# A change to a kernel

A Trainium2 kernel in raw Bass. Each change is traced through the code before it is run; then its result is given, and at the end why.

## The inputs

From the reference program:

~~~python
D_MODEL = 1024
BATCH = 1
SEQ = 256
DEPTH = 2
GRID_W = 64
CTX_LEN = 256
EPS = 1e-6
N_MOD = 6
MLA_HEADS = 4
Q_LORA = 256
KV_LORA = 128
QK_NOPE = 64
QK_ROPE = 32
V_HEAD = 64
MLA_WIDTH = MLA_HEADS * V_HEAD
MLA_SCALE = (QK_NOPE + QK_ROPE) ** -0.5
ROPE_THETA = 10000.0
Q_BLOCK = 128
SC_WIDTH = 256
SC_KERNEL = 3
SSD_HEADS = 8
SSD_HEAD_DIM = 64
SSD_WIDTH = SSD_HEADS * SSD_HEAD_DIM
SSD_GROUPS = 2
SSD_STATE = 64
SSD_CONV = 3
SSD_CHUNK = 128
SSD_GN = SSD_GROUPS * SSD_STATE
SSD_XBC = SSD_WIDTH + 2 * SSD_GN
D_MIX = MLA_WIDTH + SC_WIDTH + SSD_WIDTH
IN_MLA = Q_LORA + KV_LORA + QK_ROPE
IN_SC = 3 * SC_WIDTH
IN_SSD = SSD_WIDTH + SSD_XBC + 2 * SSD_HEADS
D_IN = IN_MLA + IN_SC + IN_SSD
D_FF = 4 * D_MODEL
HEAD_DIM = 64
PLE_DIM = 256
BLOCK = 128
N_MIXERS = 3
LN_EPS = 1e-5
DEEPNORM_ALPHA = (2 * DEPTH) ** 0.25
DEEPNORM_BETA = (8 * DEPTH) ** -0.25
A_GROUPS = ((128, 1), (512, 4), (2048, 16))
A_HEADS = D_MODEL // HEAD_DIM
A_WIDTH = A_HEADS * HEAD_DIM
def setup_inputs(seed=0):
    out = dict(first_inputs(seed))
    for name, value in second_inputs(seed + 1).items():
        if name != "x":
            out[name + "_2"] = value
    return out
def setup_inputs(seed=0):
    import zlib
    import numpy as np
    out = dict(_drawn_inputs(seed))
    spreads = {}
    factors = {'ctx': 4.209,
     'mla_q_norm': 8.0,
     'w_uq': 3.072,
     'mla_kv_norm': 8.0,
     'ssd_conv_b': 8.0,
     'ssd_d': 30.777,
     'b_sinks_2': 8.0,
     'ssd_a_log': 7.032,
     'ssd_dt_bias': 2.987,
     'ssd_norm': 3.229}
    for name, (base, spread) in spreads.items():
        noise = np.random.default_rng([zlib.crc32(name.encode()), seed]).standard_normal(out[name].shape)
        drawn = base * np.exp(spread * noise) if base else spread * noise
        out[name] = jnp.asarray(drawn.astype(out[name].dtype))
    for name, factor in factors.items():
        out[name] = (out[name] * factor).astype(out[name].dtype)
    return out
~~~

## The kernel

This version passes the check below. Parts that the changes do not touch are left out, as marked.

~~~python
import math
import numpy as np
import concourse.bass as bass
from concourse import mybir
F32 = mybir.dt.float32
F32R = mybir.dt.float32r
ALU = mybir.AluOpType
ACT = mybir.ActivationFunctionType
AX = mybir.AxisListType
P = 128
D = 1024
KC = D // P
SEQ = 256
T = 2 * SEQ
CTX = (0, SEQ)
X = (SEQ, T)
ALL = (0, T)
LAYERS = 2
EPS = 1e-6
LN_EPS = 1e-5
ALPHA = (2 * LAYERS) ** 0.25
MLA_HEADS, NOPE, ROPE, VH = 4, 64, 32, 64
QK = NOPE + ROPE
MLA_SCALE = QK ** -0.5
Q_LORA, KV_LORA = 256, 128
SSD_HEADS, STATE = 8, 64
CHUNKS = T // P
D_FF = 4 * D
COL_KV, COL_GB, COL_GC, COL_VAL, COL_Z, COL_XBC, COL_DT = 256, 416, 672, 928, 1184, 1696, 2464
D_IN = 2480
NEG = -1e30
HEAD = 64
HEADS = 16
# ... lines 34 to 39 stand in the diff
for _name, _n in (("b_mod", 48), ("g_pre_mix", 8), ("g_post_mix", 8), ("g_pre_ffn", 8), ("g_post_ffn", 8),
                  ("ssd_norm", 4), ("mla_q_norm", 2), ("mla_kv_norm", 1), ("sc_conv_w", 6), ("ssd_conv_w", 18),
                  ("ssd_conv_b", 6)):
    VEC[_name] = (_at, _n)
    _at += _n
VEC_ROWS = _at
# ... lines 46 to 52 stand in the diff
    freq = 1.0 / (np.float32(10000.0) ** (np.arange(0, HEAD, 2, dtype=np.float32) / np.float32(HEAD)))
    ang = (np.arange(SEQ, dtype=np.float32)[None, :] * freq.astype(np.float32)[:, None]).astype(np.float32)
    sign = np.where((i % HEAD) < HEAD // 2, -1.0, 1.0)[:, None]
    out["rope"] = np.stack([np.cos(ang)[i % 32], np.sin(ang)[i % 32] * sign], 1).astype(np.float32)
    half = ROPE // 2
    inv = np.float32(10000.0) ** (-np.arange(0, half, 2, dtype=np.float32) / np.float32(half))
    t = np.arange(SEQ)
    a_r = ((t // 64).astype(np.float32)[None, :] * inv[:, None]).astype(np.float32)
    a_c = ((t % 64).astype(np.float32)[None, :] * inv[:, None]).astype(np.float32)
    ang = np.concatenate([a_r, a_r, a_c, a_c], 0)
    sgn = np.where((np.arange(32) // 8) % 2 == 0, -1.0, 1.0)[:, None]
    axial = np.zeros((P, 2, SEQ), np.float32)
    axial[64:96, 0] = np.cos(ang)
    axial[64:96, 1] = np.sin(ang) * sgn
    out["axial"] = axial
    s, u = i[:, None], i[None, :]
    out["tri"] = np.stack([(s <= u), (s >= u)], 1).astype(np.float32)
    out["tri_neg"] = np.stack([np.where(s <= u, 0, NEG), np.where(s >= u, 0, NEG)], 1).astype(np.float32)
    last = np.zeros((P, 2, P), np.float32)
    last[P - 1, 0] = 1
    last[0, 1] = 1
    out["last"] = last
    sel = np.zeros((48, 16, P), np.float32)
    for h in range(16):
# ... lines 77 to 106 left out
class Waits:
    def __init__(self, engine):
        self.engine, self.reached = engine, {}
    def wait_ge(self, signal, value):
        if value > self.reached.get(signal.name, 0):
            self.reached[signal.name] = value
            self.engine.wait_ge(signal.sem, value)
class Unit:
    def __init__(self, kind, loads, n, key, id, blocks, x, t=None):
        self.kind, self.loads, self.n, self.key, self.id = kind, loads, n, key, id
        self.blocks, self.x, self.t = blocks, x, t
        self.first_half_done = False
def build(nc, A, out, counts):
    signals = {}
    def signal(name):
        signals[name] = Signal(name, nc.alloc_semaphore(name), None if counts is None else counts[name])
# ... lines 123 to 274 left out
    def region(start, items):
        made = []
        for name, shape, *dt in items:
            made.append(at(name, shape, start, *dt))
            start += size(shape)
        assert start <= end, (items[-1][0], start, end)
# ... lines 281 to 297 left out
    modT = [place(f"modT{i}", [P, 48, 2]) for i in range(LAYERS)]
# ... lines 299 to 303 left out
    dt_bias = place("dt_bias_sb", [P, LAYERS, 16])
    a_log = place("a_log_sb", [P, LAYERS, 16])
    d_skip = place("d_skip_sb", [P, LAYERS, 4])
    sinks = place("sinks_sb", [P, HEADS])
# ... lines 308 to 314 left out
    (vrow,), _ = region(R5, [("vrow", [P, 3, P])])
# ... lines 316 to 335 left out
    (XP0, XP1, TP), o = region(o, [("XP0", [P, 2, 258]), ("XP1", [P, 2, 258]), ("TP", [P, 2, 2, 258])])
    (Sin, ST, XTK), o = region(U0, [("Sin", [P, 4, 512]), ("ST", [P, 4, 512]), ("XTK", [P, 4, 640])])
    CST = at("CST", [P, T], R5 + 10 * size([P, T]), F32R)
    (FH, FL), _ = region(R5, [("FH", [P, KC, T], F32R), ("FL", [P, KC, T], F32R)])
    (R320, R321, FQ0, FQ1), _ = region(R5 + 2 * size([P, KC, T]), [(n, [P, T]) for n in ("R320", "R321", "FQ0", "FQ1")])
    XP, CV, PR, PT = [XP0, XP1], [CV0, CV1], [PR0, PR1], [PT0, PT1]
    MM_, Ce, ec, Bd = [M0, M1], [Ce0, Ce1], [ec0, ec1], [Bd0, Bd1]
    XN, H32, SQ, R32, FQ = [XN0, XN1, XN2, XN3], [H320, H321], [SQ0, SQ1], [R320, R321], [FQ0, FQ1]
    (HA, LA_, YH, YL), o = region(R3, [("HA", [P, KC, SEQ], F32R), ("LA2", [P, KC, SEQ], F32R), ("YH", [P, KC, SEQ], F32R), ("YL", [P, KC, SEQ], F32R)])
    (mask_a, mask_b, ptok), o = region(o, [("mask_a_sb", [P, 1152]), ("mask_b_sb", [P, 384]), ("ptok", [P, 2, LAYERS, 256])])
    (SH0, SH1, RR0, RR1, YA0, YA1, A0), o = region(o, [(n, [P, SEQ]) for n in ("SH0", "SH1", "RR0", "RR1")] + [("YA0", [P, 2, SEQ]), ("YA1", [P, 2, SEQ]), ("APT", [P, 1152])])
    APT = A0
    (PH, PL_), _ = region(o, [("PH", [P, 2, SEQ], F32R), ("PLo", [P, 2, SEQ], F32R)])
    (AP0, AP1), o = region(o, [("AP0", [P, 1152]), ("AP1", [P, 1152])])
    (AZ0, AZ1), o = region(o, [("AZ0", [P, 2, SEQ]), ("AZ1", [P, 2, SEQ])])
    S0 = o
    (AQ0, AQ1, AK0, AK1, AV0, AV1), o = region(o, [(n, [P, 3, 2, SEQ]) for n in ("AQ0", "AQ1", "AK0", "AK1", "AV0", "AV1")])
    (V32, PJ, SQ8, YO0, YO1), _ = region(S0, [("V32", [P, KC, SEQ]), ("PJ", [P, KC, SEQ]), ("SQ8", [P, KC, SEQ])] + [(f"YO{i}", [P, D]) for i in (0, 1)])
    YO = [YO0, YO1]
    SH, RR, YA, AP_, AZ, AQ, AK, AV = [SH0, SH1], [RR0, RR1], [YA0, YA1], [AP0, AP1], [AZ0, AZ1], [AQ0, AQ1], [AK0, AK1], [AV0, AV1]
    banks = [nc.alloc_psum_tensor(f"bank{i}", [P, 512], F32).ap() for i in range(4)]
    wide = nc.alloc_psum_tensor("bank45", [P, 1024], F32).ap()
    banks += [wide[:, 0:512], wide[:, 512:1024]]
    banks += [nc.alloc_psum_tensor(f"bank{i}", [P, 512], F32).ap() for i in (6, 7)]
# ... lines 360 to 366 stand in the diff
    small_w_in = nc.alloc_semaphore("small_w_in")
    masks_in = nc.alloc_semaphore("masks_in")
    stored = nc.alloc_semaphore("stored")
    units, steps = [], []
    def fm(w, rows, col, n, blocks, kind, key, x, t, between=None):
        src = w[rows:rows + D, col:col + n].rearrange("(k p) n -> p k n", p=P)
        u = Unit(kind, [(0, 8 * n, src)], n, key, len(units), blocks, x, t)
        units.append(u)
        unit_steps(u, between)
    def unit_steps(u, between):
        if between:
            u.first_half_done = True
            steps.append(("first_half", u))
            between()
        steps.append(("unit", u))
    def proj_unit(i, part, between=None):
        pw = A["ple_w_proj_2"][i]
        loads = [(512 * h, 512, pw[:, 512 * part + 256 * h:512 * part + 256 * h + 256].rearrange("(k p) n -> p k n", p=P)) for h in (0, 1)]
        u = Unit("proj", loads, 256, (i, part), len(units), None, ("p2", i))
        units.append(u)
        unit_steps(u, between)
    def mod_units(l, a, b):
        for i in range(a, b):
            fm(A["w_mod"][l], 0, 256 * i, 256, [(0, 256)], "mod", (l, i), None, None)
    two = [(0, P), (P, P)]
    def w_in_units(l):
        t1 = ALL if l == 0 else X
        w, x = A["w_in"][l], ("h", l, "mix")
        fm(w, 0, COL_KV, 160, [(0, P), (P, 32)], "win", (l, "kv"), x, [ALL] * 2)
        fm(w, 0, 0, 256, two, "win", (l, "q"), x, [t1] * 2)
        fm(w, 0, COL_XBC + 512, 272, two + [(256, 16)], "win", (l, "bc"), x, [ALL] * 3)
        fm(w, 0, COL_XBC, 256, two, "win", (l, "xs0"), x, [ALL] * 2)
        steps.append(("mla_norm", l))
        fm(w, 0, COL_XBC + 256, 256, two, "win", (l, "xs1"), x, [ALL] * 2)
        steps.append(("ssd_dt", l))
        fm(w, 0, COL_GC, 256, two, "win", (l, "gc"), x, [t1] * 2)
        fm(w, 0, COL_VAL, 256, two, "win", (l, "val"), x, [t1] * 2)
        steps.append(("ssd_cs", l))
        fm(w, 0, COL_GB, 256, two, "win", (l, "gb"), x, [t1] * 2)
        fm(w, 0, COL_Z, 256, two, "win", (l, "z0"), x, [t1] * 2)
        steps.append(("short_conv", l))
        fm(w, 0, COL_Z + 256, 256, two, "win", (l, "z1"), x, [t1] * 2)
# ... lines 409 to 422 left out
    for l in range(LAYERS):
# ... lines 424 to 452 left out
        for i in range(4):
            fm(A["w_out"][l], 0, 256 * i, 256, two, "wout", (l, i), ("y", l), [t1] * 2)
# ... lines 455 to 460 left out
        for g in range(4):
            for i in range(4):
                fm(A["w_ff1"][l], 0, g * D + 256 * i, 256, two, "ff1", (l, g, i), ("h", l, "ffn"), [t1] * 2)
                filler(1, (l + 1, 8))
            for i in range(4):
                fm(A["w_ff2"][l], g * D, 256 * i, 256, two, "ff2", (l, g, i), ("f", l, g), [t1] * 2)
# ... lines 467 to 472 left out
    aw = A["a_w_in_2"][0]
# ... lines 474 to 480 left out
    for i in range(LAYERS):
        x = ("x2", i)
        if i == 0:
            for hq in range(4):
                us = [(3 * g * D + off + 256 * hq, "a" + what, g) for g in range(3) for what, off in (("q", 0), ("k", D))]
                us += [(9 * D + 256 * hq, "az", 0)] + [(3 * g * D + 2 * D + 256 * hq, "av", g) for g in range(3)]
                for n, (col, kind, g) in enumerate(us):
                    fm(aw, 0, col, 256, two, kind, (i, hq, g), x, seq2)
# ... lines 489 to 492 left out
        else:
            src = A["b_w_in_2"][0]
            fm(src, 0, D, 256, [(0, P), (P, P)], "bkv", (i, 0), x, seq2)
            for hq in range(4):
                fm(src, 0, 256 * hq, 256, two, "aq", (i, hq, 0), x, seq2, att2_step if hq > 0 else None)
                if hq > 0:
                    att2_step()
                fm(src, 0, D + 256 + 256 * hq, 256, two, "az", (i, hq, 0), x, seq2, att2_step)
# ... lines 501 to 504 left out
        for j in range(4):
            fm(A["a_w_out_2" if i == 0 else "b_w_out_2"][0], 0, 256 * j, 256, two, "out2", (i, j), ("y2", i), seq2,
# ... lines 507 to 512 left out
        for j in range(4):
            fm(A["ple_w_gate_2"][i], 0, 256 * j, 256, two, "gate", (i, j), ("g2", i), seq2)
    steps.append(("out",))
    slot_due = [0] * RAW_SLOTS
    for u in units:
        slot_due[u.id % RAW_SLOTS] += 16 * len(u.loads)
        u.raw_due = slot_due[u.id % RAW_SLOTS]
# ... lines 520 to 522 left out
    last_win = {u.key[0]: u.id for u in units if u.kind == "win"}
    mla_last = {l: (l, MLA_HEADS - 1, 1) for l in range(LAYERS)}
# ... lines 525 to 528 left out
    def half_size(u):
        return 2 * u.n if u.kind == "proj" else 4 * u.n
    def segs(t):
        return [(s, slice(SEQ * s, SEQ * s + SEQ)) for s in (0, 1) if t[0] <= SEQ * s < t[1]]
    def vec(l, name, j=0, n=None):
        a, m = VEC[name]
# ... lines 535 to 540 left out
    def t_of(l):
        return ALL if l == 0 else X
    def x_parts(u):
        kind = u.x[0]
        if kind in ("h", "y"):
            return HH, HL
        if kind == "f":
            return FH, FL
        if kind == "p2":
            return PH, PL_
        return parts2(kind, u.x[1])
    def parts2(kind, i):
        return (HA, LA_) if (kind == "y2") == (i == 1) else (YH, YL)
    block = nc.Block()
    ctx_block = block.__enter__()
    @ctx_block.sync
    def _(engine):
        sp = Waits(engine)
        def load(dst, src, s):
            nc.sync.dma_start(dst, src).then_inc(s, 16)
        for j in range(2):
            load(xtok[:, j, :], A["ctx"][0, j * P:(j + 1) * P, :], x_in)
            load(xtok[:, 2 + j, :], A["x"][0, j * P:(j + 1) * P, :], x_in)
        def constant_tables():
# ... lines 565 to 570 stand in the diff
        for u in units:
            if u.id == RAW_SLOTS:
                constant_tables()
                small_weights(0)
            if u.id >= RAW_SLOTS:
                sp.wait_ge(s_lo_ready, s_lo_ready.at(2 * (u.id - RAW_SLOTS) + 1))
            for off, width, src in u.loads:
                dst = raw[u.id % RAW_SLOTS][:, off:off + width].rearrange("p (k n) -> p k n", n=u.n)
                load(dst, src, raw_in[u.id % RAW_SLOTS])
# ... lines 580 to 586 stand in the diff
                for i in range(LAYERS):
                    load(ptok[:, :, i, :], A["p_2"][i, 0].rearrange("(a p) n -> p a n", p=P), masks_in)
        for j in range(2):
            sp.wait_ge(s_out_rows, s_out_rows.at((j, 1)))
            load(out[0, j * P:(j + 1) * P, :], YO[j], stored)
        engine.wait_ge(stored, 32)
    @ctx_block.tensor
    def _(engine):
        pe = Waits(engine)
        readers = [()] * 8
        def acquire(b, *read_by):
            for signal, key in readers[b]:
                pe.wait_ge(signal, signal.at(key))
            readers[b] = read_by
            return banks[b]
        gemm_turn = [0]
        def next_bank(tag, *read_by):
            gemm_turn[0] += 1
            bank_of[tag] = gemm_turn[0] % 3
            return acquire(gemm_turn[0] % 3, *read_by)
        def block_readers(u, bi):
            if u.kind == "win":
                return ((s_val if u.key[1] == "val" else s_u_out, u.key + (bi,)),)
            if u.kind in ("aq", "ak"):
# ... lines 611 to 613 left out
            signal = {"wout": s_y_copy, "ff1": s_relu, "ff2": s_f_add, "av": s_v2, "az": s_z2, "gate": s_sg, "out2": s_v32}[u.kind]
# ... lines 615 to 628 left out
        def unit(u, halves=(0, 1)):
            if u.kind == "mod":
                b = next_bank((u.id, 0), (s_mod_row, u.key))
                pe.wait_ge(s_cs, s_cs.at(0))
                for half in (0, 1):
                    s = (2 * u.id + half) % HALF_SLOTS
                    pe.wait_ge(s_lo_ready, s_lo_ready.at(2 * u.id + half))
# ... lines 636 to 640 left out
                    ins.then_inc(*s_gemm.tick(("half", 2 * u.id + half), ("blk", u.id, half)))
# ... lines 642 to 644 left out
            if u.kind == "proj":
                xh, xl = x_parts(u)
                for half in halves:
                    s = (2 * u.id + half) % HALF_SLOTS
                    pe.wait_ge(s_lo_ready, s_lo_ready.at(2 * u.id + half))
                    for j in range(2):
                        m = 4 * u.key[1] + 2 * half + j
                        b = next_bank((u.id, 2 * half + j), (s_pj, (u.key[0], m)))
# ... lines 653 to 656 left out
                        keys = [("blk", u.id, 2 * half + j)] + ([("half", 2 * u.id + half)] if j == 1 else [])
# ... lines 658 to 661 left out
            for half in halves:
                s = (2 * u.id + half) % HALF_SLOTS
                pe.wait_ge(s_lo_ready, s_lo_ready.at(2 * u.id + half))
                for bi, (c0, m) in enumerate(u.blocks):
                    t = u.t[bi]
                    token_major = u.kind == "av" or (u.kind == "bkv" and bi == 1)
                    if half == 0:
                        if token_major and u.kind == "bkv":
                            open_[bi] = tuple(next_bank((u.id, 1 + tt), *block_readers(u, 1 + tt)) for tt in (0, 1))
                        else:
                            open_[bi] = next_bank((u.id, bi), *block_readers(u, bi))
                    b = open_[bi]
                    for kk in range(4):
# ... lines 675 to 677 left out
                        if u.kind == "av":
# ... lines 679 to 697 left out
                    if bi == len(u.blocks) - 1:
                        keys.append(("half", 2 * u.id + half))
                    if half == 1:
                        keys.append(("blk", u.id, bi))
                    if keys:
                        ins.then_inc(*s_gemm.tick(*keys))
        def init():
            engine.wait_ge(vec_in, 16 * (1 + len(VEC2)))
            rows(2)
        def rows(i):
            n = VEC_ROWS if i < 2 else VEC2_ROWS
            b = next_bank(("vec", i), (s_vt, i))
            nc.tensor.transpose(b[:, 0:n], vrow[0:n, i, :], ident[0:n, 0:n]).then_inc(*s_init_t.tick(("vec", i)))
        def init_x():
            engine.wait_ge(rows_in, 16 * LAYERS * len(VEC))
            rows(0)
            rows(1)
            engine.wait_ge(x_in, 64)
# ... lines 716 to 720 left out
        def total(summed, key, src, n, ready, ready_key, read_by):
            b = acquire(7, read_by)
            pe.wait_ge(ready, ready.at(ready_key))
            nc.tensor.matmul(b[:, 0:n], ones, src, start=True, stop=True).then_inc(*summed.tick(key))
# ... lines 725 to 734 left out
        def mla_proj(l):
            t = t_of(l)
            n = t[1] - t[0]
            engine.wait_ge(small_w_in, 32 * (l + 1))
# ... lines 739 to 873 left out
        def att2(ih):
# ... lines 875 to 882 left out
            for g in range(G):
                pe.wait_ge(s_rope2, s_rope2.at((i, h // 4, g, "aq", blk)))
# ... lines 885 to 893 left out
        def att2_turn(ih, batches):
# ... lines 895 to 903 left out
            for n in batches:
                b = acquire(6 if n % 2 == 0 else 7, (s_pt2, (ih, n)))
                for o, src in dst:
                    if o // 512 == n:
                        ins = nc.tensor.transpose(b[:, o % 512:o % 512 + P], p_[:, src:src + P], ident)
# ... lines 909 to 937 left out
        def p_split(i):
            engine.wait_ge(masks_in, 64)
# ... lines 940 to 942 left out
                    ins = nc.tensor.transpose(b[:, k * SEQ + j * P:k * SEQ + (j + 1) * P], ptok[:, j, i, k * P:(k + 1) * P], ident)
            ins.then_inc(*s_p_t.tick(i))
        def out_step():
            for j in range(2):
                for k in range(KC):
                    if k % 4 == 0:
                        b = acquire(3 + k // 4, (s_out_rows, (j, k // 4)))
                    pe.wait_ge(s_x2_new, s_x2_new.at((1, k)))
                    ins = nc.tensor.transpose(b[:, (k % 4) * P:(k % 4) * P + P], XT[:, k, SEQ + j * P:SEQ + (j + 1) * P], ident)
                    if k % 4 == 3:
                        ins.then_inc(*s_out_t.tick((j, k // 4)))
        for st in steps:
            kind, args = st[0], st[1:]
            if kind == "unit":
                unit(args[0], (1,) if args[0].first_half_done else (0, 1))
            elif kind == "first_half":
                unit(args[0], (0,))
            elif kind == "init":
                init()
            elif kind == "init_x":
                init_x()
            elif kind == "mod_flush":
                mod_flush()
            elif kind == "norm_sum":
# ... lines 967 to 973 stand in the diff
                mla_norm(*args)
            elif kind == "mla_proj":
                mla_proj(*args)
            elif kind == "mla_att":
                mla_att(*args)
            elif kind == "ssd_dt":
                ssd_dt(*args)
            elif kind == "ssd_cs":
                ssd_cs(*args)
            elif kind == "ssd_tok":
                ssd_tok(*args)
            elif kind == "ssd_g":
                ssd_g(*args)
            elif kind == "ssd_state":
                ssd_state(*args)
            elif kind == "ssd_head":
                ssd_head(*args)
            elif kind == "ssd_out":
                ssd_out(*args)
            elif kind == "att2":
                newest, next_, oldest = args
                if oldest:
                    att2_pv(oldest)
                if next_:
                    att2_turn(next_, (0,))
                if newest:
                    att2(newest)
                if next_ and next_[0] == 0:
                    att2_turn(next_, (1, 2))
            elif kind == "p_split":
                p_split(*args)
            elif kind == "ln_sum":
                ln_sum(*args)
            elif kind == "ln":
                ln(*args)
            elif kind == "out":
                out_step()
    @ctx_block.scalar
    def _(engine):
        act = Waits(engine)
        nc.scalar.dma_start(ident, A["k_ident"]).then_inc(vec_in, 16)
        for name, (r, m) in VEC2.items():
            src = {"c": A["c"][0], "c_ctx": A["c_ctx"]}.get(name)
# ... lines 1017 to 1022 stand in the diff
        def splits(upto):
            while split_at[0] <= min(upto, N_HALF - 1):
                h = split_at[0]
                u = units[h // 2]
                if h % 2 == 0:
                    engine.wait_ge(raw_in[u.id % RAW_SLOTS], u.raw_due)
                if h >= HALF_SLOTS:
                    act.wait_ge(s_gemm, s_gemm.at(("half", h - HALF_SLOTS)))
                n = half_size(u)
                f(whi[h % HALF_SLOTS][:, 0:n], raw[u.id % RAW_SLOTS][:, (h % 2) * n:(h % 2) * n + n], ACT.Copy)\
                    .then_inc(*s_hi_ready.tick(h))
                split_at[0] += 1
        late = []
        def run_late():
            while late:
                late.pop(0)()
                act.wait_ge(*so_far())
        def bank(u, bi):
            act.wait_ge(s_gemm, s_gemm.at(("blk", u.id, bi)))
            return banks[bank_of[(u.id, bi)]]
        def square_y(l, which, m):
            t = t_of(l)
            if which == "mix":
                act.wait_ge(s_y_copy, s_y_copy.at((l, m // 2, m % 2)))
            else:
                act.wait_ge(s_f_add, s_f_add.at((l, 3, m // 2, m % 2)))
            if m >= 2:
                act.wait_ge(s_acc, s_acc.at(("p", l, which, m - 2)))
            f(SQ[m % 2][:, t[0]:t[1]], YM[:, m, t[0]:t[1]], ACT.Square, scale=2 * D ** -0.5).then_inc(*s_sq.tick(("p", l, which, m)))
# ... lines 1052 to 1058 stand in the diff
            kind = u.kind
            if kind == "mod":
                n = mod_no[u.key]
                if n >= 2:
                    act.wait_ge(s_mod_col, s_mod_col.at(mods[n - 2]))
                act.wait_ge(s_gemm, s_gemm.at(("blk", u.id, 1)))
                f(mrow[n % 2][0:4, :], banks[bank_of[(u.id, 0)]][0:4, 0:256], ACT.Copy).then_inc(*s_mod_row.tick(u.key))
            elif kind == "win":
                l, part = u.key
                if part == "val":
                    return
                for bi, (c0, m) in enumerate(u.blocks):
                    b = bank(u, bi)
                    t = u.t[bi]
                    ps = b[0:m, 0:t[1] - t[0]]
                    key = s_u_out.tick
                    if part == "kv" and bi == 0:
                        f(CK, ps, ACT.Copy).then_inc(*key(u.key + (bi,)))
                    elif part == "kv":
                        f(KR[64:96, :], ps, ACT.Copy).then_inc(*key(u.key + (bi,)))
                    elif part in ("q", "gc", "gb"):
                        dst = {"q": QC, "gc": GC, "gb": GB}[part]
                        f(dst[:, bi, t[0]:t[1]], ps, ACT.Copy).then_inc(*key(u.key + (bi,)))
                    elif part in ("z0", "z1"):
# ... lines 1083 to 1122 left out
            elif kind in ("aq", "ak") or kind == "bkv":
# ... lines 1124 to 1133 left out
                if kind == "bkv":
                    for tt in (0, 1):
                        b = bank(u, 1)
                        b = banks[bank_of[(u.id, 1 + tt)]]
                        src = b[:, 0:P].rearrange("p (h d) -> p h d", h=2)
                        for dup in (0, 1):
                            ins = f(AV[0][:, 0:2, tt, 64 * dup:64 * dup + 64], src, ACT.Copy)
                        ins.then_inc(*s_vb2.tick(tt))
            elif kind == "av":
# ... lines 1143 to 1153 left out
            elif kind == "proj":
                i, part = u.key
                for n in range(4):
                    if n == 2:
                        splits(2 * u.id + 3)
# ... lines 1159 to 1192 left out
        def half_root(summed, key, src, dst, eps):
            act.wait_ge(summed, summed.at(key))
            f(dst, src, ACT.Abs_reciprocal_sqrt, bias=eps_c[:, eps:eps + 1]).then_inc(*s_rs.tick(key))
# ... lines 1196 to 1265 left out
        def ssd_dt(l):
            act.wait_ge(s_ab, s_ab.at(l))
            f(EX, AB, ACT.Exp, scale=-1.0).then_inc(*s_ex.tick(l))
            f(AA[:, 0, :], a_log[:, l, :], ACT.Exp).then_inc(*s_aa.tick(l))
# ... lines 1270 to 1326 left out
        def att2(ih):
# ... lines 1328 to 1331 left out
            for j, (a, n) in enumerate(((0, G * P), (G * P, G * SEQ))):
# ... lines 1333 to 1335 left out
                if i == 1:
                    f(small[:, c + 8 + j:c + 9 + j], sinks[:, h:h + 1], ACT.Exp, bias=small[:, c + 2 + j:c + 3 + j])\
# ... lines 1338 to 1344 left out
            for n in range((G * 384 + 511) // 512):
                w = min(512, G * 384 - 512 * n)
                act.wait_ge(s_t2, s_t2.at((ih, n)))
                f(APT[:, 512 * n:512 * n + w], banks[6 if n % 2 == 0 else 7][:, 0:w], ACT.Copy).then_inc(*s_pt2.tick((ih, n)))
        def att2_y(ih):
            i, h = ih
            if h % 4 == 3:
                act.wait_ge(s_ya, s_ya.at(ih))
                for b in (0, 1):
                    k = 2 * (h // 4) + b
                    f(parts2("y2", i)[0][:, k, :], YA[(h // 4) % 2][:, b, :], ACT.Copy).then_inc(*s_y2_hi.tick((i, k)))
        act.wait_ge(s_ones, s_ones.at(1))
        for st in steps:
            kind, args = st[0], st[1:]
            act.wait_ge(*so_far())
            if kind == "unit":
                unit(args[0])
            elif kind == "init":
                init()
            elif kind == "init_x":
                init_x()
            elif kind == "silu_c":
                silu_c()
            elif kind == "norm_sum":
# ... lines 1369 to 1375 stand in the diff
            elif kind == "post":
                post(*args)
            elif kind == "mla_norm":
                mla_norm(*args)
            elif kind == "mla_proj":
                mla_proj(*args)
            elif kind == "mla_att":
                mla_att(*args)
            elif kind == "ssd_dt":
                ssd_dt(*args)
            elif kind == "ssd_cs":
                ssd_cs(*args)
            elif kind == "ssd_tok":
                ssd_tok(*args)
            elif kind == "ssd_g":
                ssd_g(*args)
            elif kind == "ssd_state":
                ssd_state(*args)
            elif kind == "ssd_head":
                ssd_head(*args)
            elif kind == "ssd_out":
                ssd_out(*args)
            elif kind == "y_split":
                y_split(*args)
# ... lines 1400 to 1435 left out
    def _(engine):
        dve = Waits(engine)
# ... lines 1438 to 1440 left out
        def splits(upto):
            while split_at[0] <= min(upto, N_HALF - 1):
                h = split_at[0]
                u = units[h // 2]
                dve.wait_ge(s_hi_ready, s_hi_ready.at(h))
                n = half_size(u)
                v.tensor_tensor(wlo[h % HALF_SLOTS][:, 0:n], raw[u.id % RAW_SLOTS][:, (h % 2) * n:(h % 2) * n + n],
                                whi[h % HALF_SLOTS][:, 0:n].bitcast(F32), ALU.subtract).then_inc(*s_lo_ready.tick(h))
                split_at[0] += 1
        late = []
        def run_late():
            while late:
                late.pop(0)()
                dve.wait_ge(*so_far())
        def chain(ins):
            ins.then_inc(*s_dve_chain.tick(s_dve_chain.n))
            dve.wait_ge(*so_far())
        def bank(u, bi):
            dve.wait_ge(s_gemm, s_gemm.at(("blk", u.id, bi)))
            return banks[bank_of[(u.id, bi)]]
        def rest(dst, src, hi, ready):
            v.tensor_tensor(dst, src, hi.bitcast(F32), ALU.subtract).then_inc(*ready)
        def add_square(key, k, sl):
            dve.wait_ge(s_sq, s_sq.at(key + (k,)))
            if k == 0:
                ins = v.tensor_copy(ACC[:, sl], SQ[0][:, sl])
            else:
                dve.wait_ge(s_acc, s_acc.at(key + (k - 1,)))
                ins = v.tensor_tensor(ACC[:, sl], ACC[:, sl], SQ[k % 2][:, sl], ALU.add)
            ins.then_inc(*s_acc.tick(key + (k,)))
# ... lines 1471 to 1477 stand in the diff
            kind = u.kind
            if kind == "mod":
                n = mod_no[u.key]
                if n > 0:
                    mod_flush(mods[n - 1])
            elif kind == "win":
                l, part = u.key
                if part == "val":
                    for bi in (0, 1):
                        t = u.t[bi]
                        b = bank(u, bi)
                        dve.wait_ge(s_u_out, s_u_out.at((l, "gc", bi)))
                        dve.wait_ge(s_pads, s_pads.at(l))
                        s0, ns = (0, 2) if l == 0 else (1, 1)
                        v.tensor_tensor(TP[:, bi, s0:2, 1:257], b[:, 0:t[1] - t[0]].rearrange("p (s t) -> p s t", s=ns),
                                        GC[:, bi, t[0]:t[1]].rearrange("p (s t) -> p s t", s=ns), ALU.mult)\
                            .then_inc(*s_val.tick((l, "val", bi)))
                elif part in ("bc", "xs0", "xs1"):
                    for bi in (0, 1):
                        j = 4 + bi if part == "bc" else 2 * int(part[2]) + bi
                        n = xp_turn[0]
                        dve.wait_ge(s_u_out, s_u_out.at(u.key + (bi,)))
                        if n >= 2:
                            dve.wait_ge(s_xc, s_xc.at(("n", n - 2)))
                        conv(l, "ssd_conv_w", j, 6, XP[n % 2], CV[n % 2].rearrange("p (s t) -> p s t", s=2), s_conv, n)
# ... lines 1503 to 1539 left out
            elif kind in ("aq", "ak", "bkv"):
                for bi in ((0, 1) if kind != "bkv" else (0,)):
# ... lines 1542 to 1550 left out
                    if kind != "bkv":
                        if hq >= 2:
                            dve.wait_ge(s_s2, s_s2.at((i, 4 * (hq - 2) + 3)))
                        dst = (AQ if kind == "aq" else AK)[hq % 2]
# ... lines 1555 to 1595 left out
        def conv(l, name, j, blocks, src, dst, signal, key, s0=0):
            dve.wait_ge(s_vt, s_vt.at(l))
            w = [vec(l, name, blocks * k + j) for k in range(3)]
            chain(v.tensor_scalar(dst, src[:, s0:2, 0:256], w[0], None, ALU.mult))
            chain(v.scalar_tensor_tensor(out=dst, in0=src[:, s0:2, 1:257], scalar=w[1], in1=dst, op0=ALU.mult, op1=ALU.add))
            ins = v.scalar_tensor_tensor(out=dst, in0=src[:, s0:2, 2:258], scalar=w[2], in1=dst, op0=ALU.mult, op1=ALU.add)
# ... lines 1602 to 1627 left out
        def refine(key, src, h, tmp, eps):
            dve.wait_ge(s_rs, s_rs.at(key))
            chain(v.scalar_tensor_tensor(out=tmp, in0=h, scalar=-1.0, in1=h, op0=ALU.mult, op1=ALU.mult))
            chain(v.scalar_tensor_tensor(out=tmp, in0=src, scalar=4 * eps, in1=tmp, op0=ALU.add, op1=ALU.mult))
# ... lines 1632 to 1730 left out
        def short_conv(l):
            t = t_of(l)
            s0 = 0 if l == 0 else 1
            for j in (0, 1):
                dve.wait_ge(s_val, s_val.at((l, "val", j)))
                y = YM[:, 2 + j, t[0]:t[1]]
                conv(l, "sc_conv_w", j, 2, TP[:, j], y.rearrange("p (s t) -> p s t", t=SEQ), None, None, s0)
                dve.wait_ge(s_u_out, s_u_out.at((l, "gb", j)))
                v.tensor_tensor(y, y, GB[:, j, t[0]:t[1]], ALU.mult).then_inc(*s_sc.tick((l, j)))
        def ssd_dt(l):
            dve.wait_ge(s_ssd_a, s_ssd_a.at((l, "dt")))
            ps = banks[3][:, 0:64].rearrange("p (c h) -> p c h", c=4)
            v.tensor_tensor(XR, ps, bc(dt_bias[:, l:l + 1, :], [P, 4, 16]), ALU.add).then_inc(*s_xr.tick(l))
# ... lines 1744 to 1812 left out
        def ssd_head(l, h):
# ... lines 1814 to 1838 left out
            if h > 0:
# ... lines 1840 to 1842 left out
                v.scalar_tensor_tensor(out=YM[r, 4 + g // 2, t0:T], in0=XC[r, g // 2, t0:T], scalar=d_skip[r, l, g // 2:g // 2 + 1],
# ... lines 1844 to 1865 left out
        def att2(ih):
# ... lines 1867 to 1871 left out
            if ih == (0, 0):
                engine.wait_ge(masks_in, 64)
# ... lines 1874 to 1906 left out
            if h % 4 == 3:
                buf = (h // 4) % 2
                hi, lo = parts2("y2", i)
                for b in (0, 1):
                    k = 2 * (h // 4) + b
                    dve.wait_ge(s_y2_hi, s_y2_hi.at((i, k)))
                    rest(lo[:, k, :], YA[buf][:, b, :], hi[:, k, :], s_parts_y2.tick((i, k)))
        dve.wait_ge(s_ones, s_ones.at(1))
        for at_step, st in enumerate(steps):
            kind, args = st[0], st[1:]
            dve.wait_ge(*so_far())
            if kind == "unit":
                unit(args[0])
            elif kind == "silu_c":
                dve.wait_ge(s_cs_hi, s_cs_hi.at(0))
                v.tensor_tensor(cs[:, :, 2:4], cs32.rearrange("p c k -> p k c"), cs[:, :, 0:2].bitcast(F32), ALU.subtract)\
                    .then_inc(*s_cs.tick(0))
            elif kind == "mod_flush":
                for key in mods:
                    if at_step > mod_step[key] and key not in flushed:
                        mod_flush(key)
            elif kind == "mod_fuse":
                mod_fuse(*args)
            elif kind == "norm_sum":
# ... lines 1931 to 1937 stand in the diff
            elif kind == "post":
                post(*args)
            elif kind == "mla_norm":
                run_late()
                mla_norm(*args)
            elif kind == "mla_proj":
                mla_proj(*args)
            elif kind == "mla_att":
                mla_att(*args)
            elif kind == "short_conv":
                short_conv(*args)
            elif kind == "ssd_dt":
                ssd_dt(*args)
            elif kind == "ssd_cs":
                ssd_cs(*args)
            elif kind == "ssd_state":
                ssd_state(*args)
            elif kind == "ssd_rec":
                ssd_rec(*args)
            elif kind == "ssd_head":
                ssd_head(*args)
            elif kind == "ssd_out":
                ssd_out(*args)
            elif kind == "y_split":
# ... lines 1962 to 1978 left out
                    .then_inc(*s_p_lo.tick(i))
            elif kind == "ln_sum":
                i = args[0]
                run_late()
                dve.wait_ge(s_ln_stat, s_ln_stat.at((i, "mean")))
                for k in range(KC):
                    v.tensor_tensor(V32[:, k, :], V32[:, k, :], SH[0], ALU.subtract).then_inc(*s_ln_d.tick((i, k)))
            elif kind == "ln":
                i = args[0]
                refine(("ln", i), banks[7][:, 0:SEQ], SH[1], RR[1], LN_EPS)
                dve.wait_ge(s_inv, s_inv.at(("ln", i)))
                hi, lo = parts2("g2", i)
                for k in range(KC + 1):
                    if k < KC:
                        v.scalar_tensor_tensor(out=V32[:, k, :], in0=V32[:, k, :], scalar=vec2(f"ln_g{i}", k), in1=SH[1],
                                               op0=ALU.mult, op1=ALU.mult).then_inc(*s_ln_v.tick((i, k)))
                    if k > 0:
                        dve.wait_ge(s_ln_v, s_ln_v.at((i, k - 1)))
                        dve.wait_ge(s_g2_hi, s_g2_hi.at((i, k - 1)))
                        v.scalar_tensor_tensor(out=lo[:, k - 1, :], in0=V32[:, k - 1, :], scalar=vec2(f"ln_b{i}", k - 1),
                                               in1=hi[:, k - 1, :].bitcast(F32), op0=ALU.add, op1=ALU.subtract)\
                            .then_inc(*s_parts_g2.tick((i, k - 1)))
    @ctx_block.gpsimd
# ... lines 2002 to 2023 stand in the diff
        nc.gpsimd.memset(small, 0.0).then_inc(*s_ones.tick(1))
        for st in steps:
            kind, args = st[0], st[1:]
            pool.wait_ge(*so_far())
            if kind == "norm":
                l, which = args
                t = ALL if which == "mix" else t_of(l)
                sl = slice(t[0], t[1])
                pool.wait_ge(s_inv, s_inv.at(("n", l, which)))
                for k in range(1, KC, 2):
                    pool.wait_ge(*so_far())
                    if k >= 4:
                        pool.wait_ge(s_hh, s_hh.at((l, which, k - 4)))
                        pool.wait_ge(s_h32, s_h32.at((l, which, k - 4)))
                    nc.gpsimd.tensor_tensor(XN[k % 4][:, sl], XT[:, k, sl], RS[:, sl], ALU.mult)\
                        .then_inc(*s_xn_pool.tick((l, "n", which, k)))
                if which == "mix":
                    if l > 0:
                        pool.wait_ge(s_x_new, s_x_new.at((l - 1, "ffn", KC - 1)))
                    nc.gpsimd.memset(CST[0:48].bitcast(F32), 0.0)
                    nc.gpsimd.memset(XP0, 0.0)
                    nc.gpsimd.memset(XP1, 0.0)
                    nc.gpsimd.memset(TP, 0.0).then_inc(*s_pads.tick(l))
# ... lines 2047 to 2068 left out
    return {name: s.mine for name, s in signals.items()}
_INS = ['x', 'c', 'ctx', 'c_ctx', 'w_mod', 'b_mod', 'g_pre_mix', 'w_in', 'mla_q_norm', 'w_uq', 'mla_kv_norm', 'w_ukv',
        'sc_conv_w', 'ssd_conv_w', 'ssd_conv_b', 'ssd_a_log', 'ssd_dt_bias', 'ssd_d', 'ssd_norm', 'w_out',
        'g_post_mix', 'g_pre_ffn', 'w_ff1', 'w_ff2', 'g_post_ffn', 'p_2', 'a_w_in_2', 'a_w_out_2', 'b_w_in_2',
        'b_sinks_2', 'b_w_out_2', 'ln_g_2', 'ln_b_2', 'ple_w_proj_2', 'ple_w_gate_2']
def kernel(**inputs):
# ... lines 2075 to 2079 left out
    def program(counts):
        nc = _bacc.Bacc("TRN2", target_bir_lowering=False, num_devices=1)
        arrays, A = {}, {}
        for name in _INS:
            a = _np.ascontiguousarray(inputs[name])
            arrays[f"in_{name}_dram"] = a
            A[name] = nc.dram_tensor(f"in_{name}_dram", a.shape, _mybir.dt.from_np(a.dtype), kind="ExternalInput").ap()
        for name, a in tables.items():
            arrays[f"k_{name}_dram"] = a
            A["k_" + name] = nc.dram_tensor(f"k_{name}_dram", a.shape, _mybir.dt.from_np(a.dtype), kind="ExternalInput").ap()
        out = nc.dram_tensor("out_0_dram", (1, SEQ, D), F32, kind="ExternalOutput").ap()
        return nc, arrays, build(nc, A, out, counts)
# ... lines 2092 to 2095 left out
~~~

## The check

Each version is built for the chip and then run in the instruction-level simulator with its race detector on. The run must end, and the outputs must be finite and agree with the reference within bounds. A version can fail by a data race, a semaphore race, a deadlock, NaN or inf, wrong values, a read of memory that it has not written, or a refusal by the build. The simulator fills memory that was never written with NaN and refuses most reads of bytes that still belong to an earlier tile.

## Change 1, to the kernel above

~~~diff
--- before.py
+++ after.py
@@ -34,6 +34,7 @@
 SCALE = HEAD ** -0.5
 RAW_SLOTS, HALF_SLOTS = 3, 4
 UNIT_COLS = 272
+AHEAD = 4
 HALF = 4 * UNIT_COLS
 VEC = {}
 _at = 0
@@ -46,7 +47,7 @@
 VEC2 = {"c": (0, 8), "c_ctx": (8, 8), "ln_g0": (16, 8), "ln_g1": (24, 8), "ln_b0": (32, 8), "ln_b1": (40, 8)}
 VEC2_ROWS = 48
 LOG1P_TERMS = 9
-CONSTS, SHARED = 6, 4 * LAYERS + 1
+CONSTS = 6 + 4 * LAYERS + 1
 def constants():
     i = np.arange(P)
     out = {"ident": np.eye(P, dtype=np.float32)}
@@ -360,7 +361,6 @@
     bank_of = {}
     raw_in = [nc.alloc_semaphore(f"raw_in{i}") for i in range(RAW_SLOTS)]
     consts_in = nc.alloc_semaphore("consts_in")
-    shared_in = nc.alloc_semaphore("shared_in")
     x_in = nc.alloc_semaphore("x_in")
     vec_in = nc.alloc_semaphore("vec_in")
     rows_in = nc.alloc_semaphore("rows_in")
@@ -565,6 +565,14 @@
             for name, dst in (("rope", rope), ("axial", axial), ("tri", tri), ("tri_neg", tri_neg), ("last", last)):
                 load(dst, A["k_" + name], consts_in)
             load(sel[0:48], A["k_sel"], consts_in)
+            for l in range(LAYERS):
+                nc.sync.dma_start(dt_bias[:, l, :], A["ssd_dt_bias"][l].rearrange("a b -> (a b)").partition_broadcast(P)).then_inc(consts_in, 16)
+                nc.sync.dma_start(a_log[:, l, :], A["ssd_a_log"][l].rearrange("a b -> (a b)").partition_broadcast(P)).then_inc(consts_in, 16)
+                for odd in (0, 1):
+                    with nc.allow_non_contiguous_dma(reason="eight values per layer"):
+                        nc.sync.dma_start(d_skip[64 * odd:64 * odd + 64, l, :],
+                                            A["ssd_d"][l].rearrange("(j two) -> two j", two=2)[odd].partition_broadcast(64)).then_inc(consts_in, 16)
+            nc.sync.dma_start(sinks, A["b_sinks_2"][0].partition_broadcast(P)).then_inc(consts_in, 16)
         def small_weights(l):
             load(w_uq, A["w_uq"][l].rearrange("(k p) n -> p k n", p=P), small_w_in)
             load(w_ukv, A["w_ukv"][l], small_w_in)
@@ -580,7 +588,7 @@
             if u.kind == "win" and u.key == (1, "kv"):
                 sp.wait_ge(s_mla_v, s_mla_v.at((0, 3)))
                 small_weights(1)
-            if u.kind == "aq" and u.key == (0, 0, 0):
+            if u.kind == "av" and u.key == (0, 0, 0):
                 sp.wait_ge(s_parts2, s_parts2.at((0, KC - 1)))
                 load(mask_a, A["k_mask_a"], masks_in)
                 load(mask_b, A["k_mask_b"], masks_in)
@@ -967,7 +975,6 @@
                 norm_sum(*args)
             elif kind == "consts":
                 engine.wait_ge(consts_in, 16 * CONSTS)
-                engine.wait_ge(shared_in, 16 * SHARED)
             elif kind == "post":
                 post(*args)
             elif kind == "mla_norm":
@@ -1017,6 +1024,14 @@
             if src is None:
                 src = A[name[:4] + "_2"][int(name[-1])]
             nc.scalar.dma_start(vrow[r:r + m, 2, :], src.rearrange("(a p) -> a p", p=P)).then_inc(vec_in, 16)
+        for l in range(LAYERS):
+            for name, (r, m) in VEC.items():
+                src = A[name][l]
+                if name in ("sc_conv_w", "ssd_conv_w"):
+                    src = src.rearrange("a (b p) -> (a b) p", p=P)
+                else:
+                    src = src.rearrange("(a p) -> a p", p=P)
+                nc.scalar.dma_start(vrow[r:r + m, l, :], src).then_inc(rows_in, 16)
         f = nc.scalar.activation
         Signal.newest[0] = None
         split_at = [0]
@@ -1052,7 +1067,7 @@
         xp_turn = [0]
         sh_turn = [0]
         def unit(u):
-            splits(2 * u.id + (2 if u.kind == "proj" else 3))
+            splits(2 * u.id + (3 if u.kind == "proj" else AHEAD))
             act.wait_ge(*so_far())
             run_late()
             act.wait_ge(*so_far())
@@ -1369,7 +1384,6 @@
                 norm_sum(*args)
             elif kind == "consts":
                 engine.wait_ge(consts_in, 16 * CONSTS)
-                engine.wait_ge(shared_in, 16 * SHARED)
                 f(sel_r[0:48], sel[0:48], ACT.Copy).then_inc(*s_sel.tick(0))
             elif kind == "norm":
                 norm(*args)
@@ -1471,7 +1485,7 @@
         xp_turn = [0]
         sh_turn = [0]
         def unit(u):
-            splits(2 * u.id + 3)
+            splits(2 * u.id + (3 if u.kind == "proj" else AHEAD))
             dve.wait_ge(*so_far())
             run_late()
             dve.wait_ge(*so_far())
@@ -1931,7 +1945,6 @@
                 norm_sum(*args)
             elif kind == "consts":
                 engine.wait_ge(consts_in, 16 * CONSTS)
-                engine.wait_ge(shared_in, 16 * SHARED)
                 v.tensor_scalar(sinks8, sinks, 1.0 / SCALE, None, ALU.mult).then_inc(*s_sinks8.tick(0))
             elif kind == "norm":
                 norm(*args)
@@ -2002,22 +2015,6 @@
     def _(engine):
         pool = Waits(engine)
         Signal.newest[0] = None
-        for l in range(LAYERS):
-            for name, (r, m) in VEC.items():
-                src = A[name][l]
-                if name in ("sc_conv_w", "ssd_conv_w"):
-                    src = src.rearrange("a (b p) -> (a b) p", p=P)
-                else:
-                    src = src.rearrange("(a p) -> a p", p=P)
-                nc.gpsimd.dma_start(vrow[r:r + m, l, :], src).then_inc(rows_in, 16)
-        for l in range(LAYERS):
-            nc.gpsimd.dma_start(dt_bias[:, l, :], A["ssd_dt_bias"][l].rearrange("a b -> (a b)").partition_broadcast(P)).then_inc(shared_in, 16)
-            nc.gpsimd.dma_start(a_log[:, l, :], A["ssd_a_log"][l].rearrange("a b -> (a b)").partition_broadcast(P)).then_inc(shared_in, 16)
-            for odd in (0, 1):
-                with nc.allow_non_contiguous_dma(reason="eight values per layer"):
-                    nc.gpsimd.dma_start(d_skip[64 * odd:64 * odd + 64, l, :],
-                                        A["ssd_d"][l].rearrange("(j two) -> two j", two=2)[odd].partition_broadcast(64)).then_inc(shared_in, 16)
-        nc.gpsimd.dma_start(sinks, A["b_sinks_2"][0].partition_broadcast(P)).then_inc(shared_in, 16)
         nc.gpsimd.memset(ones, 1.0).then_inc(*s_ones.tick(0))
         nc.gpsimd.memset(eps_c[:, 0:1], 4 * EPS)
         nc.gpsimd.memset(eps_c[:, 1:2], 4 * LN_EPS)
~~~

### Trace

1. Hunks in order.
   - `AHEAD = 4` is new. `CONSTS` becomes `6 + 4 * LAYERS + 1`, `SHARED` goes, and semaphore `shared_in` goes.
   - `constant_tables()` on SP gains the loads of `dt_bias`, `a_log`, `d_skip` and `sinks` on `consts_in`.
   - The mask and `ptok` loads move from unit aq (0,0,0) to unit av (0,0,0).
   - Three `shared_in` waits go (PE, ACT, DVE).
   - The `vrow` row loads (`rows_in`) move from Pool to the ACT queue.
   - `splits` in `unit` on ACT and DVE reaches `2 * u.id + 4`, or +3 for proj (ACT had +2 for proj).
   - Pool loses its DMA block.

2. Does the `consts_in` count agree? `constant_tables` issues rope, axial, tri, tri_neg and last (5), sel (1), then per layer dt_bias, a_log and two d_skip halves (8 for two layers), then sinks (1). That is 15, and `6 + 4 * 2 + 1` is 15. PE, ACT and DVE wait for 240, the full total. Full counts from all DMAs are what the Trainium skill's DMA page asks for, so no partial count can satisfy the wait.

3. Are the moved tables read before they arrive? `dt_bias` and `d_skip` are read on DVE (`ssd_dt`, `ssd_head`), `a_log` on ACT (`ssd_dt`), and `sinks` on DVE (`sinks8`, directly after the wait) and ACT (`att2`). Each reader passes its own `engine.wait_ge(consts_in, 16 * CONSTS)` at step "consts". The old `shared_in` wait stood on the next line of that step, so the guard point is unchanged. SP issues the tables at `u.id == RAW_SLOTS`, ahead of any `s_lo_ready` wait, so they wait on nothing. All are plain fp32 copies, legal for a hardware queue: no cast and no accumulate. A repeated source is allowed.

4. Rows: ACT now issues 2 × 11 DMAs on `rows_in`, and PE `init_x` waits `16 * LAYERS * len(VEC)` = 352. The destinations `vrow[r:r+m, l, :]` with l = 0, 1 are disjoint from `vrow[r:r + m, 2, :]`. They are issued before any ACT compute and wait on nothing. No remaining wait names `shared_in`.

5. Masks: `masks_in` still receives mask_a, mask_b and two ptok loads, 64. The wait `s_parts2.at((0, KC - 1))` moves with them, so the bytes are still overwritten only after that event. Key (0, 0, 0) with kind "av" exists: `(i, hq, g)` at hq = 0, g = 0. In the list `us`, order is aq, ak three times, az, then av g0, so the load is seven units later. Can a consumer wait before SP gets there? SP reaches av g0 after `s_lo_ready` of the unit three before it, which is second half of ak g2. The first `att2` step, for (0, 0), comes after the units of hq 0, so that consumer comes later. `p_split` also waits `masks_in`; its place in `steps` is left out. A `p_split` ahead of these units would block PE and stop the lo chain; the printed lines do not show one.

6. The split slots. At u, half h = 2u+4 goes in slot `h % 4` = slot of 2u. ACT waits `s_gemm.at(("half", h - HALF_SLOTS))`, that is half 2u, the first half of unit u itself. Before, the last was 2u+3, needing half 2u-1. DVE writes `wlo` after `s_hi_ready.at(h)`, which follows that ACT wait, so `whi` and `wlo` are both guarded against overwriting.

7. Raw slots. u = 0: halves 0 to 4; half 4 is unit 2, slot 2, loaded with no wait. u = 1: halves 5, 6; half 6 is unit 3, slot 0, whose load waits `s_lo_ready.at(1)`, done in u = 0. Middle, u = 50: half 104 is unit 52, whose load waits lo half 2·49+1 = 99, already split. The end is clipped by `min(upto, N_HALF - 1)`. The next load in a slot waits the lo of both halves, so `u.raw_due` remains an exact sum and no other unit's DMA can fill it.

8. Can ACT's wait for half 2u deadlock? PE half 2u needs lo 2u (split by unit u-1 or sooner), its banks, and its x. PE, ACT, DVE and Pool walk one `steps` list, so ACT and DVE work belonging to earlier steps is already issued. Two exceptions deserve trial: work deferred in `late`, which runs after `splits`, and PE's own place. On u = 0, PE mod waits `s_cs`; ACT's old unit 0 already waited for `("blk", u.id, 1)`, so silu_c must precede it.

9. Banks: three rotate. With two blocks per unit, unit u's second block takes the bank of unit u-1's first block. Printed readers: win copies on ACT, `s_val` on DVE, both inside unit u-1's body, not in `late`. "bc" opens three banks after q, whose copies are also in the ACT body. For val then gb, DVE's `s_val` product is in unit val, which DVE finishes before unit gb's `splits`. For bkv, the `s_vb2` copies are in the body too. Bodies for ff1, ff2, out2, av, gate and part of proj are left out, so whether any bank read there is deferred cannot be seen.

10. Operands: would half 2u need x values held in `late`? The critical pair is the last ff1 unit followed by ff2, whose x is FH and FL. The first half runs `for kk in range(4)`, which over K of eight tiles is k = 0 to 3. Those come from ff1 i = 0 and 1, and anything deferred from i = 1 is run at the unit after it, before ff2. Only k = 6, 7 from i = 3 can still be late, and these belong to the second half. So the extra lookahead stays on the safe side: half 2u is awaited, not 2u+1. For y2, DVE's printed `att2` writes the lo part in its step body.

11. Proj differs: its halves are column halves, each over all of K, and the change keeps it at 3. ACT now takes 2u+3 at the start, where it waited until `n == 2`. That wait is half 2u-1, unit u-1's second half on PE. If u-1 is a proj, its block 3 takes the bank of its own block 0, read under `s_pj`; ACT walks n = 0..3 of unit u-1 before unit u. The inner `splits(2 * u.id + 3)` becomes empty. A unit with `first_half` runs its half earlier on PE, with att2 between; ACT meets those att2 steps before unit u, so the half order stays monotonic.

12. SP blocking: after win (1,"kv") SP waits `s_mla_v` (0,3), a layer 0 event. Half 2u+4 needs a raw load one unit further on than 2u+3, but SP's wait there depends on layer 0 work already ordered before those units.

13. Weighing. Counts, slots and guards agree. The riskiest new access is the rewrite of `whi` slot 2u % 4 during unit u, closed by `act.wait_ge(s_gemm, s_gemm.at(("half", h - HALF_SLOTS)))`. What remains is a possible deadlock through deferred bank reads or an early `p_split`, neither visible in printed lines. The forecast is that this version passes, with a hang as the leading alternative.

Verdict before the run: it passes the check (chance of passing: 80 in 100).

### Result

The version passed the check.

## Why change 1 passed

A near version deadlocked:

~~~text
DeadlockException: Deadlock detected!
simulate(): machine quiescent with 12 timeline(s) still parked — deadlock:
  Core 0: DVE waits for ACT, ACT waits for SP, SP waits for DVE.
  Core 0: DVE is stuck at I-18479 (TensorTensor, kernel.py:1461): hi_ready (Sem135) is 282 and must be >= 283. ACT I-14085 (Activation, kernel.py:1047) would add 1, but comes 1 instruction after I-14084, where ACT is stuck; 135 more instructions would add to it.
[cut]
~~~

From that version to this one:

~~~diff
--- before.py
+++ after.py
@@ -589,5 +589,5 @@
                 sp.wait_ge(s_mla_v, s_mla_v.at((0, 3)))
                 small_weights(1)
-            if u.kind == "aq" and u.key == (0, 0, 0):
+            if u.kind == "av" and u.key == (0, 0, 0):
                 sp.wait_ge(s_parts2, s_parts2.at((0, KC - 1)))
                 load(mask_a, A["k_mask_a"], masks_in)
~~~

The place most easily broken is the stall of SP's in-order weight loads on `s_parts2`. With `AHEAD = 4`, `splits` at unit u takes half 2u+4, the first half of unit u+2, so that unit's raw load must not stand behind a wait needing DVE's later work.

The printed loops give 20 win, 8 wout and 64 ff units, and the 48 rows of `b_mod` per layer imply 24 mod units per layer, 48 in all (the `mod_units` calls are left out), so `aq` (0, 0, 0) is likely unit 140 and unit 139 the last ff2. In the near version SP loads unit 140, then waits `s_parts2.at((0, KC - 1))`. At unit 139 ACT needs `raw_in` of unit 141, which SP has not issued. DVE needs `hi_ready` 283, which is half 282, the first half of unit 141. `s_parts2` comes only after DVE gets past unit 139. That is the printed cycle DVE, ACT, SP, DVE; the message does not name the semaphores of the other two waits.

`if u.kind == "av" and u.key == (0, 0, 0):` puts the stall at unit 147, so units 141 to 147 load first. The old reach of +3 stopped at half 281, unit 140, already loaded; that protected the earlier kernel. The rule comes from the code and the message.

On a chip. No chip run of this version is shown, and a pass in the simulator leaves that open.

The trace in hindsight. The forecast was right, but the deciding risk was not closed. Step 5 asked only whether the masks come too early or too late, never why the old place fails with the new reach. Step 12 had the right fact, "one unit further on than 2u+3", yet tried it only at `win` (1,"kv"), not at the `s_parts2` wait.

False in step 5: "second half of ak g2". The list runs aq0, ak0, aq1, ak1, aq2, so three units before av g0 is aq g2.

Step 5's doubt about `p_split` and step 9's about deferred bank reads rested on left-out lines; the pass settles both for the simulator. The other numbers hold: 15 constants, 352, half 104 with load wait 99.

To carry over. When a change makes engines convert weights further ahead, recount for each wait inside the in-order load loop which unit's load stands behind it, and whether that wait's producer first needs that unit.
